# A change to a kernel

A Trainium2 kernel in raw Bass for eight cores. Each change is traced through the code before it is run; then its result is given, and at the end why.

## The inputs

From the reference program:

~~~python
D_MODEL = 1024
BATCH = 8
SEQ = 4096
DEPTH = 1
D_MIX = D_MODEL
D_CONV = D_MIX // 2
D_RNN = D_MIX - D_CONV
N_RNN_HEADS = 8
RNN_HEAD_DIM = D_RNN // N_RNN_HEADS
CONV_WIDTH = 31
RNN_CONV_WIDTH = 4
RG_C = 8.0
D_FF = ((8 * D_MODEL // 3 + 127) // 128) * 128
N_SUBLAYERS = 3
MACARON_W = 0.5
EPS = 1e-6
kernel_name = "hymba_style_conformer_rglru_macaron_adaln_block"
def setup_inputs(seed: int = 0) -> dict:
    key = jax.random.key(seed)
    ks = jax.random.split(key, 32)
    f32 = jnp.float32
    L = DEPTH
    nrm = lambda k, shape, s: jax.random.normal(k, shape, f32) * s
    gain = lambda k, shape: 1.0 + 0.05 * jax.random.normal(k, shape, f32)
    a0 = jax.random.uniform(ks[20], (L, D_RNN), f32, 0.9, 0.999)
    s = a0 ** (1.0 / RG_C)
    lru_lambda = jnp.log(s) - jnp.log1p(-s)
    return {
        "x": jax.random.normal(ks[0], (BATCH, SEQ, D_MODEL), f32),
        "c": jax.random.normal(ks[1], (BATCH, D_MODEL), f32),
        "w_mod": nrm(ks[2], (L, D_MODEL, 3 * N_SUBLAYERS * D_MODEL), 0.5 * D_MODEL ** -0.5),
        "b_mod": nrm(ks[3], (L, 3 * N_SUBLAYERS * D_MODEL), 0.02),
        "g_ffn1": gain(ks[4], (L, D_MODEL)),
        "w_ffn1_in": nrm(ks[5], (L, D_MODEL, 2 * D_FF), D_MODEL ** -0.5),
        "w_ffn1_out": nrm(ks[6], (L, D_FF, D_MODEL), D_FF ** -0.5),
        "g_mix": gain(ks[7], (L, D_MODEL)),
        "w_in": nrm(ks[8], (L, D_MODEL, 2 * D_CONV + 2 * D_RNN), D_MODEL ** -0.5),
        "conv_w": nrm(ks[9], (L, CONV_WIDTH, D_CONV), CONV_WIDTH ** -0.5),
        "conv_b": nrm(ks[10], (L, D_CONV), 0.02),
        "ln_g": gain(ks[11], (L, D_CONV)),
        "ln_b": nrm(ks[12], (L, D_CONV), 0.02),
        "rnn_conv_w": nrm(ks[13], (L, RNN_CONV_WIDTH, D_RNN), RNN_CONV_WIDTH ** -0.5),
        "rnn_conv_b": nrm(ks[14], (L, D_RNN), 0.02),
        "w_a": nrm(ks[15], (L, N_RNN_HEADS, RNN_HEAD_DIM, RNN_HEAD_DIM), RNN_HEAD_DIM ** -0.5),
        "b_a": nrm(ks[16], (L, D_RNN), 0.02),
        "w_i": nrm(ks[17], (L, N_RNN_HEADS, RNN_HEAD_DIM, RNN_HEAD_DIM), RNN_HEAD_DIM ** -0.5),
        "b_i": nrm(ks[18], (L, D_RNN), 0.02),
        "lru_lambda": lru_lambda,
        "w_out": nrm(ks[19], (L, D_MIX, D_MODEL), D_MIX ** -0.5),
        "g_ffn2": gain(ks[21], (L, D_MODEL)),
        "w_ffn2_in": nrm(ks[22], (L, D_MODEL, 2 * D_FF), D_MODEL ** -0.5),
        "w_ffn2_out": nrm(ks[23], (L, D_FF, D_MODEL), D_FF ** -0.5),
        "w_fmod": nrm(ks[24], (D_MODEL, 2 * D_MODEL), 0.5 * D_MODEL ** -0.5),
        "b_fmod": nrm(ks[25], (2 * D_MODEL,), 0.02),
        "g_final": gain(ks[26], (D_MODEL,)),
    }
~~~

## The kernel

This version passes the check below. Parts that the changes do not touch are left out, as marked.

~~~python
import numpy as np
import concourse.bass as bass
import concourse.mybir as mybir
from contextlib import ExitStack
from concourse.bass_utils import run_bass_kernel_spmd
F32 = mybir.dt.float32
BF16 = mybir.dt.bfloat16
AF = mybir.ActivationFunctionType
ALU = mybir.AluOpType
D = 1024
DFF = 2816
SEQ = 4096
T = 512
# ... lines 14 to 16 left out
FC = 22
HK = 11
# ... lines 19 to 32 left out
M_SH1, M_SC1, M_GT1, M_SH2, M_SC2, M_GT2, M_SH3, M_SC3, M_GT3, M_SHF, M_SCF = range(0, 88, 8)
B11, B21, B22, T1, T2, T3, T4 = range(7)
NS = 8
US, OS = 66, 32
NB = 4
WSLOTS = 8
# ... lines 39 to 53 left out
ROWS = {0: [M_GT1], 1: [M_SC2, M_SH2, M_GT2], 2: [M_SC3], 3: [M_SH3], 4: [M_GT3], 5: [M_SCF], 6: [M_SHF]}
# ... lines 55 to 59 left out
        self.at = {}
# ... lines 61 to 63 left out
    def then_inc(self, sig, key, by=1):
        if self.ins is None:
            sig.n += by
            sig.at[key] = sig.n
        else:
            self.ins.then_inc(sig.sem, by)
        return self
# ... lines 71 to 74 left out
    def wait_ge(self, sig, key):
        if self.h is None:
            return
        v = sig.at[key]
        if self.met.get(sig, 0) < v:
            self.met[sig] = v
            self.h.wait_ge(sig.sem, v)
    def matmul(self, out, lhsT, rhs, start, stop, more=False):
        return Made(self.h and self.h.matmul(out, lhsT=lhsT, rhs=rhs, start=start, stop=stop, skip_group_check=more))
    def activation(self, out, in_, func, bias=0.0, scale=1.0):
        return Made(self.h and self.h.activation(out=out, in_=in_, func=func, bias=bias, scale=scale))
    def tensor_tensor(self, out, in0, in1, op):
        return Made(self.h and self.h.tensor_tensor(out=out, in0=in0, in1=in1, op=op))
    def stt(self, out, in0, scalar, in1, op0, op1, accum_out=None):
        if accum_out is None:
            return Made(self.h and self.h.scalar_tensor_tensor(out=out, in0=in0, scalar=scalar, in1=in1, op0=op0, op1=op1))
        return Made(self.h and self.h.scalar_tensor_tensor(out=out, in0=in0, scalar=scalar, in1=in1, op0=op0, op1=op1, accum_out=accum_out))
# ... lines 92 to 95 left out
    def tensor_copy(self, out, in_):
        return Made(self.h and self.h.tensor_copy(out=out, in_=in_))
# ... lines 98 to 101 left out
    def dma(self, out, in_):
        return Made(self.h and self.h.dma_start(out=out, in_=in_))
class Ring:
    def __init__(self):
        self.order, self.place, self.over = [], {}, {}
    def take(self, key):
        if key not in self.place:
# ... lines 109 to 111 left out
    def done(self, key, sig, event, slot):
        self.over[key] = (sig, event, slot)
class Norm:
    def __init__(self, key, tile, x, landed, out, scale, shift, before):
        self.key, self.tile, self.x, self.landed, self.out = key, tile, x, landed, out
        self.scale, self.shift, self.before = scale, shift, before
def build_program(n_tiles=SEQ // T):
    nc = bass.Bass("TRN2", target_bir_lowering=False)
    dt_in = lambda name, shape: nc.dram_tensor(name, shape, F32, kind="ExternalInput").ap()
    x_d = dt_in("x", [n_tiles * 512, 2 * T])
# ... lines 122 to 124 left out
    wmod_d = dt_in("wmod", [88 * 128, 1024])
# ... lines 126 to 134 left out
    row = lambda d, n: d[n * 128:(n + 1) * 128, :]
    with ExitStack() as es:
        sb = lambda name, shape, dt=F32: es.enter_context(nc.sbuf_tensor("sb_" + name, shape, dt))
        signal = lambda name: Signal(es.enter_context(nc.semaphore(name)))
        hid_t = sb("hid", [128, 44 * 512], BF16)
        half_t = sb("half", [128, 7 * 2048], BF16)
        slab_t = [sb(f"slab{i}", [128, 2048], BF16)[:] for i in range(WSLOTS)]
# ... lines 142 to 147 left out
        vecs = sb("vecs", [128, NV])[:]
        gates = sb("gates", [128, 8, 128], BF16)[:]
        modr = sb("modr", [128, 88])[:]
        modv = sb("modv", [128, 88])[:]
        gs_t = sb("gs", [128, 32])[:]
        gth_t = sb("gth", [128, 16])[:]
        lam4, lam8 = sb("lam4", [128, 4])[:], sb("lam8", [128, 4])[:]
        bah = sb("bah", [128, 8])[:]
        hst = sb("hst", [128, 4])[:]
        uh = sb("uh", [128, 12])[:]
# ... lines 158 to 164 stand in the diff
        OUTB = (1, 2, 3, 0)
        K = lambda i, n=1: ar_t[:, 1024 * i:1024 * (i + n)]
        h2 = lambda i, e: ar_t[:, 512 * (2 * i + e):512 * (2 * i + e) + 512]
        b1 = lambda i, q: ar_t[:, 256 * (4 * i + q):256 * (4 * i + q) + 256].bitcast(BF16)
        hid = lambda hf, t2, k: hid_t[:, 512 * ((2 * hf + t2) * HK + k):][:, 0:512]
        half = lambda m, k: half_t[:, 2048 * m + 512 * k:][:, 0:512]
        half_row = lambda m: half_t[:, 2048 * m:2048 * m + 2048]
        ga = lambda j: gate_t[:, 512 * (j % 2):][:, 0:512]
        gb = lambda j: gate_t[:, 1024 + 512 * (j % 2):][:, 0:512]
        gc = lambda j: gate_t[:, 2048 + 512 * (j % 2):][:, 0:512]
        ux = lambda n: ux_t[:, (T + 3) * n:(T + 3) * n + T + 3]
        XN2 = [gate_t[:, 0:1024], gate_t[:, 1024:2048], gate_t[:, 2048:3072], ux_t[:, 0:1024]]
        XN = [K(i) for i in range(4)]
# ... lines 178 to 181 left out
        col = lambda t, n: t[:, n:n + 1]
        gs = {M_SC1: gs_t[:, 0:8], M_SC2: gs_t[:, 8:16], M_SC3: gs_t[:, 16:24], M_SCF: gs_t[:, 24:32]}
        gth = {M_GT1: gth_t[:, 0:8], M_GT3: gth_t[:, 8:16]}
        eps_ap, lnh_ap = cst[:, 0:1], cst[:, 1:2]
        s_prod = signal("s_prod")
# ... lines 187 to 189 left out
        s_evict = signal("s_evict")
        s_nact = signal("s_nact")
        s_mact = signal("s_mact")
        s_gate = signal("s_gate")
        s_sums = signal("s_sums")
        s_res = signal("s_res")
        s_ndve = signal("s_ndve")
        s_mdve = signal("s_mdve")
        s_rows = signal("s_rows")
        s_first = signal("s_first")
        s_firsta = signal("s_firsta")
        s_const = signal("s_const")
        slab_in = {q: [signal(f"s_slab{q}{i}") for i in range(WSLOTS)] for q in ("sp", "pl")}
        slab_kept = [signal(f"s_kept{i}") for i in range(WSLOTS)]
        k_in = [signal(f"s_kin{i}") for i in range(18)]
        k_out = [signal(f"s_kout{i}") for i in range(18)]
        x2_in = [signal(f"s_x2in{i}") for i in range(4)]
        x2_out = [signal(f"s_x2out{i}") for i in range(4)]
        cx_in = [signal(f"s_cxin{i}") for i in range(5)]
# ... lines 209 to 214 left out
        ring = Ring()
# ... lines 216 to 218 left out
        summing = lambda s: s in (0, 1, 4)
        by_dve = summing
        up_w = lambda s: "w1i" if s < 4 else "w2i"
# ... lines 222 to 227 stand in the diff
            return Norm((s, "e%d" % p, i), 2 * p + i, xs, x2_in if i else k_in[0:4],
                        [xs[f // 2][:, 512 * (f % 2):512 * (f % 2) + 512] for f in range(8)], M_SCF, M_SHF, None)
        def norms(s):
            out = []
            if s < NS - 1:
                nxt, pr = s + 1, (s + 1) % 4
                msc, msh = (M_SC1, M_SH1) if nxt < 4 else (M_SC3, M_SH3)
                for t2 in range(2):
                    rows_ = ((B11, B21), (T1, B22))[t2]
                    out.append(Norm((s, "f", t2), 2 * pr + t2, XN2 if t2 else XN, x2_in if t2 else k_in[0:4],
# ... lines 238 to 260 left out
        S, DD = [K(12), K(14)], K(16)[:, 0:512].bitcast(BF16)
# ... lines 262 to 324 left out
        def slab_source(key):
# ... lines 326 to 341 left out
            return "pl" if s == 0 else "sp", row((w_src if s == 0 else w_scr)[nm], r + key[2]), 2048
        def kept_place(key):
            kind, s = key[0], key[1]
            if kind == "i":
                return row(w_scr[up_w(s)], key[2])[:, 0:2048]
            if kind == "o":
                w = 512 * (KG[key[3]][1] - KG[key[3]][0])
                return row(w_scr[dn_w(s)], 3 * key[2] + key[3])[:, 0:w]
            nm, r = {"glu": ("win", 4), "ux": ("win", 0), "uy": ("win", 2), "dcw": ("dcw", 0), "wout": ("wout", 0)}[kind]
# ... lines 351 to 358 stand in the diff
            q.wait_ge(sig, event)
            if ("k", old) in kept_at:
                q.wait_ge(slab_kept[n % WSLOTS], old)
        def kept_before(key):
            kind, s = key[0], key[1]
            if kind == "i":
# ... lines 365 to 367 left out
                raw, sums = ("i", base, key[2], 0), ("i", 4 if base else 1, key[2], 1)
# ... lines 369 to 383 left out
        def weight_sums(q, s, j):
            key, src = ("i", s, j, 1), ("i", s, j, 0)
            i, made = ring.place[src] % WSLOTS, slab_t[ring.place[key] % WSLOTS]
            slab_free(q, ring.place[key])
            q.wait_ge(slab_in["pl" if casting(s) else "sp"][i], src)
            blk = lambda n: slab_t[i][:, 512 * n:512 * n + 512]
            out = lambda n: made[:, 512 * n:512 * n + 512]
            a21, a11, a12, a22 = (blk(n) for n in range(4))
            q.tensor_tensor(out(0), a21, a22, ALU.add).then_inc(s_sums, ("s1",) + key)
            q.tensor_tensor(out(2), a11, a21, ALU.subtract)
            q.wait_ge(s_sums, ("s1",) + key)
            q.tensor_tensor(out(1), out(0), a11, ALU.subtract).then_inc(s_sums, ("s2",) + key)
            q.wait_ge(s_sums, ("s2",) + key)
            q.tensor_tensor(out(3), a12, out(1), ALU.subtract).then_inc(s_sums, key)
        def tensor_program(pe):
# ... lines 399 to 401 left out
            def side(name, sig, event):
                b = SIDE[turn[0] % 3]
                turn[0] += 1
                if b in over:
                    pe.wait_ge(*over[b])
                over[b] = (sig, event)
                side_bank[name] = b
                return b
            def slab(key):
                i = ring.take(key)
                who = slab_source(key)[0]
                if who == "dve":
                    pe.wait_ge(s_sums, key)
                else:
                    pe.wait_ge(slab_in[who][i], key)
                return slab_t[i]
            def product(s, j, name, b, m, first):
# ... lines 419 to 422 left out
                w = slab(("i", s, j, part))
                for k in range(4):
                    got = pe.matmul(bank(b), w[:, 128 * (c + k):128 * (c + k) + 128], half(m, k), first and k == 0, k == 3, not first)
                return got
            def p_a(s, j):
                b = XB[j % 3]
                if b in over:
# ... lines 430 to 466 stand in the diff
            def p_e(s, j):
                pe.wait_ge(*copied("c0", s, j))
                product(s, j, "S4", ZB, B22, False).then_inc(s_prod, ("e", s, j))
            def first_sums(t2, b):
                pe.wait_ge(s_first, ("d", t2))
                pe.matmul(bank(b), ones, DD[:, 0:512], True, False)
# ... lines 473 to 483 stand in the diff
                            w = slab(("i", 0, j, 0))
                            for e in range(2):
# ... lines 486 to 491 stand in the diff
                        pe.wait_ge(s_firsta if e else s_first, ("raw", 0, j, e))
                        for k in range(8):
                            pe.wait_ge(s_firsta, ("h0", 1, k))
# ... lines 495 to 510 stand in the diff
                for u in range(8):
                    if t == GLU[u]:
                        c, i = divmod(u, 2)
                        w = slab(("glu", p, c))
                        o = side((p, "gg", u), s_mact, (p, "gg", u))
                        pe.wait_ge(s_nact, ((BESIDE[p] - 1, "m", i), "h", 7))
                        for k in range(8):
                            got = pe.matmul(bank(o), w256(w, k, 128), hb(i, k), k == 0, k == 7)
                        got.then_inc(s_mix, (p, "gg", u))
                        o = side((p, "gv", u), s_mdve, (p, "u", u))
                        for k in range(8):
                            got = pe.matmul(bank(o), w256(w, k, 0), hb(i, k), k == 0, k == 7)
# ... lines 523 to 525 left out
                for k_ in range(8):
                    c, n = divmod(k_, 2)
                    if t == RUN[k_]:
                        w = slab(("ux", p, c // 2))
                        o = side((p, "ux", k_), s_mact, (p, "ux", k_))
                        for k in range(8):
                            got = pe.matmul(bank(o), w256(w, k, 128 * (c % 2)), hb(n, k), k == 0, k == 7)
# ... lines 533 to 574 left out
                for u in range(16):
                    if t == COUT[u]:
# ... lines 577 to 582 left out
                        for k in range(8):
                            rhs = yc_tile(i, k) if k < 4 else yr_tile(2 * (k - 4) + i)
                            got = pe.matmul(bank(o), w256(w, k, 128 * e), rhs, k == 0, k == 7)
# ... lines 586 to 598 left out
            for s in range(NS):
                for j in range(first_j(s), FC):
                    at[0] = slot_of(s, 3 * j)
# ... lines 602 to 607 left out
                    slot(s, 3 * j + 1)
                    p_c(s, j)
# ... lines 610 to 615 stand in the diff
                last = s == NS - 1
                blocks = [(fc, t2, e, slice(0, T)) for fc in range(4) for t2 in range(2) for e in range(2)]
# ... lines 618 to 620 left out
                for o, (fc, t2, e, cs) in enumerate(blocks):
                    b = OUTB[o % 4]
                    pe.wait_ge(*over[b])
                    over[b] = (s_res, (s, o))
                    n = 0
                    for g, (k0, k1) in enumerate(KG):
                        w, nk = slab(("o", s, fc, g)), k1 - k0
                        for hf in range(2):
                            for k in range(k0, k1):
                                if o == 0:
# ... lines 631 to 635 left out
                                    if n == 21:
                                        pe.wait_ge(s_gate, ("hd", s, FC - 1))
                                        pe.wait_ge(s_gate, ("hb", s, FC - 1))
                                if n == 11:
                                    slot(s, US + 2 * o)
                                got = pe.matmul(bank(b), w[:, 128 * ((hf if e == 0 else 3 - hf) * nk + k - k0):][:, 0:128], hid(hf, t2, k), n == 0, n == 21)
                                n += 1
                    got.then_inc(s_out, (s, o))
                    slot(s, US + 2 * o + 1)
                    if last or o % 4 == 3:
                        if not last or e == 1:
                            for g in range(3):
                                ring.done(("o", s, fc, g), s_out, (s, o), at[0])
# ... lines 649 to 656 stand in the diff
        cx = lambda c: (K(11), K(15), half_row(T2).bitcast(F32), half_row(T3).bitcast(F32), half_row(T4).bitcast(F32))[c % 5]
        def final_pe(pe, i, side):
            o = side(("end", i), s_nact, ("end", i, "ln"))
            pe.wait_ge(s_ndve, ("end", i, "d"))
            pe.matmul(bank(o), ones, DD[:, 0:512], True, False)
            pe.matmul(bank(o), ones, DD[:, 512:1024], False, True).then_inc(s_stat, ("end", i))
        def final_act(act, i):
            for f, d in ((0, 0), (1, 1), (2, 1), (3, 1)):
                act.wait_ge(s_res, (NS - 1, 8 * i + 2 * f + 1))
                if f == 0:
                    act.wait_ge(s_ndve, (chain[-1].key, "d") if i == 0 else ("end", 0, "d"))
# ... lines 668 to 680 left out
        def final_dve(dve, i):
# ... lines 682 to 689 left out
            dve.tensor_tensor(DD, S[0], S[1], ALU.add).then_inc(s_ndve, ("end", i, "d"))
            dve.wait_ge(s_nact, ("end", i, "r"))
            for f in range(4):
                dve.tensor_tensor(two(final_x[i][f]), two(final_x[i][f]), twice(rbuf, 512), ALU.mult).then_inc(s_ndve, ("end", i, "x", f))
        def scalar_program(act):
            def u_copies(s, j):
                b = XB[j % 3]
                act.wait_ge(s_prod, ("a", s, j))
                if j > first_j(s):
                    act.wait_ge(s_evict, ("ga", s, j - 1))
# ... lines 700 to 706 stand in the diff
                    act.wait_ge(s_gate, ("hb", s, j - 2))
                elif s > 0 and all_norms[s - 1][3] is not None:
                    if all_norms[s - 1][3].key[1][0] == "e":
                        for f in range(4):
                            act.wait_ge(x2_out[f], (all_norms[s - 1][3].key, f))
                    act.wait_ge(s_nact, (all_norms[s - 1][3].key, "h", 7))
# ... lines 713 to 725 stand in the diff
            def first_act():
                act.wait_ge(s_crow, "in")
                act.activation(K(17), K(17), AF.Silu).then_inc(s_firsta, "crow")
                for t2 in range(2):
                    x, land = (XN2, x2_in) if t2 else (XN, k_in)
                    for f, d in ((0, 0), (1, 1), (2, 1), (3, 1)):
                        act.wait_ge(land[f], ("x", t2, f))
                        if f > 1:
                            act.wait_ge(s_first, ("s%d" % (f - 1), t2))
                        elif t2 and f == 0:
                            act.wait_ge(s_first, ("d", 0))
                        act.activation(S[d], x[f], AF.Square).then_inc(s_firsta, ("sq", t2, f))
                    r = rbuf
# ... lines 739 to 745 stand in the diff
                        act.wait_ge(s_vecs, "in")
# ... lines 747 to 778 stand in the diff
                for u in range(8):
                    if t == GLU[u] + 1:
# ... lines 781 to 783 left out
                        act.activation(h2(13, u % 2), bank(side_bank[p, "gg", u]), AF.Tanh, 0.0, 0.5).then_inc(s_mact, (p, "gg", u))
# ... lines 785 to 905 left out
        def vector_program(dve):
# ... lines 907 to 914 left out
            def one_less(p, b):
                dve.wait_ge(s_mact, (p, "a2", b, 1))
                dve.tensor_scalar(K(14, 2), K(14, 2), 1.0, ALU.subtract, -1e-18, ALU.min).then_inc(s_mdve, (p, "m1", b))
            def copies(s, j, name):
                if name == "c0":
                    dve.wait_ge(s_prod, ("b", s, j))
                    dve.wait_ge(s_gate, ("hb", s, j - 2))
                    dve.tensor_copy(gc(j), bank(ZB)).then_inc(s_gate, ("c0", s, j))
                else:
                    dve.wait_ge(s_prod, ("c", s, j))
                    dve.wait_ge(s_gate, ("hb", s, j - 2))
                    dve.tensor_copy(gb(j), bank(XB[j % 3])).then_inc(s_gate, ("gb0", s, j))
            def hide_b(s, j):
# ... lines 928 to 939 stand in the diff
                    t2, fc, e = o // 8, o // 2 % 4, o % 2
                    x, land, key = final_x[t2][fc], k_in[4 + 4 * t2 + fc], (s, t2, fc)
                else:
                    i = 4 + 2 * (fc % 2) + t2
                    x, land, key = K(i), k_in[i], (s, t2, fc)
                g, b = gth[M_GT1 if s < 4 else M_GT3], OUTB[o % 4]
                dve.wait_ge(s_out, (s, o))
                dve.wait_ge(land, key)
                dve.wait_ge(s_rows, ("half", M_GT1 if s < 4 else M_GT3))
                v = x[:, 512 * e:512 * e + 512]
                dve.stt(v, bank(b), col(g, 2 * fc + e), v, ALU.mult, ALU.add).then_inc(s_res, (s, o))
            def mod_row(m, q, buf):
                dve.stt(buf, buf, 1.0, K(17), ALU.mult, ALU.mult, col(modr, m + q)).then_inc(s_rows, ("r", m + q))
# ... lines 953 to 964 left out
            def late_rows(s, t):
                rows_ = [(m, q) for m in ROWS.get(s, []) for q in range(8)]
# ... lines 967 to 973 left out
            def first_dve():
# ... lines 975 to 987 left out
                def x_sums(t2):
# ... lines 989 to 991 left out
                    dve.wait_ge(s_first, ("s1", t2))
                    dve.tensor_tensor(S[0], S[0], S[1], ALU.add).then_inc(s_first, ("s2", t2))
                    dve.wait_ge(s_firsta, ("sq", t2, 3))
                    dve.wait_ge(s_first, ("s2", t2))
                    if t2:
                        dve.wait_ge(s_stat, ("x", 0))
                    dve.tensor_tensor(DD, S[0], S[1], ALU.add).then_inc(s_first, ("d", t2))
                def x_scale(t2):
                    x = XN2 if t2 else XN
                    dve.wait_ge(s_firsta, ("r", t2))
# ... lines 1002 to 1013 stand in the diff
                x_scale(0)
                for q in range(2, 8):
# ... lines 1016 to 1057 stand in the diff
                    if t == GLU[u] + 1:
                        dve.wait_ge(s_mact, (p, "gg", u))
                        dve.wait_ge(s_mix, (p, "gv", u))
                        if u >= 2:
                            dve.wait_ge(ut_out[u % 2], (p, u - 2))
                        dve.stt(b1(12, u % 2), h2(13, u % 2), 1.0, bank(side_bank[p, "gv", u]), ALU.add, ALU.mult).then_inc(s_mdve, (p, "u", u))
# ... lines 1064 to 1177 left out
            for s in range(NS):
                j0 = first_j(s)
                for j in range(j0, FC):
# ... lines 1181 to 1187 left out
                    elif by_dve(s):
                        weight_sums(dve, s, j + 1)
# ... lines 1190 to 1192 left out
                    slot(s, 3 * j + 1)
                    if j > j0:
                        hide_b(s, j - 1)
# ... lines 1196 to 1201 stand in the diff
                add_x(s, FC - 1)
                hide_b(s, FC - 1)
                hide_a(s, FC - 1)
                for o in range(16):
# ... lines 1206 to 1209 left out
                    if s < NS - 1 and by_dve(s + 1) and o == 15:
                        weight_sums(dve, s + 1, 0)
# ... lines 1212 to 1214 left out
        ROW0 = lambda s: 3 * NB + 8 if s == 0 else 5 if s in MIXER else 0
        def sync_program(sp, ahead):
            def first_loads():
                sp.dma(vecs, vecs_d[:, :]).then_inc(s_vecs, "in", 16)
# ... lines 1219 to 1232 stand in the diff
                if who != "sp":
                    return
                i = n % WSLOTS
                slab_free(sp, n)
                for old in kept_before(key):
                    sp.wait_ge(slab_kept[ring.place[old] % WSLOTS], old)
                sp.dma(slab_t[i][:, 0:w], src).then_inc(slab_in["sp"][i], key, 16)
            def keep(key):
                i = ring.place[key] % WSLOTS
# ... lines 1242 to 1287 left out
            def load_res(s, t2, f):
# ... lines 1289 to 1294 left out
                else:
# ... lines 1296 to 1302 left out
                    else:
                        sp.wait_ge(s_first, ("hid", 1, NB - 1))
                if s >= 4:
                    sp.wait_ge(*stored_mix[tile, f])
                sp.dma(K(i), row(x_d if s < 4 else xm_d, 4 * tile + f)).then_inc(k_in[i], (s, t2, f), 16)
            def rows_in(s, t):
                rows_ = [(m, q) for m in ROWS.get(s, []) for q in range(8)]
                n = t - ROW0(s)
                if 0 <= n < len(rows_):
                    m, q = rows_[n]
                    if n >= 4:
# ... lines 1314 to 1320 stand in the diff
                    else:
                        sp.wait_ge(s_nact, (all_norms[s - 1][0].key, "h", 7))
                    sp.dma(K(n % 4), row(wmod_d, m + q)).then_inc(k_in[n % 4], ("row", m + q), 16)
# ... lines 1324 to 1407 left out
        def pool_program(pool, ahead):
            def cast(n):
                key = ring.order[n]
                who, src, w = slab_source(key)
                if who != "pl":
                    return
                i = n % WSLOTS
                slab_free(pool, n)
                pool.dma(slab_t[i][:, 0:w], src).then_inc(slab_in["pl"][i], key, 16)
# ... lines 1417 to 1441 left out
            def slot(s, t):
# ... lines 1443 to 1456 left out
                if s == 1 and t == 40:
                    pool.dma(gates, gates_d[:, :].rearrange("p (c n) -> p c n", c=8)).then_inc(s_gates, "in", 16)
                for w in range(4):
                    n = all_norms[s][w]
                    if n is not None and n.key[1][0] == "e":
                        for f in range(4):
                            if t == min(US + NORM_AT[s][w] + 9 + (f + 1) // 2, US + OS - 1):
# ... lines 1464 to 1476 stand in the diff
                    slot(s, t)
            for i in range(2):
                for f in range(4):
                    pool.wait_ge(s_nact, ("end", i, "h", 2 * f + 1))
                    pool.dma(row(y_d, 4 * (2 * 3 + i) + f), final_x[i][f]).then_inc(k_out[4 + 4 * i + f], ("end", i, f), 16)
# ... lines 1482 to 1506 left out
    col = lambda v, n: f(v).reshape(n, 128).T
    x = f(inputs["x"]); c = f(inputs["c"])
    S = n_tiles * T
# ... lines 1510 to 1592 left out
~~~

## The check

Each version is built for the chip and then run in the instruction-level simulator with its race detector on. The run must end, and the outputs must be finite and agree with the reference within bounds. A version can fail by a data race, a semaphore race, a deadlock, NaN or inf, wrong values, a read of memory that it has not written, or a refusal by the build. The simulator fills memory that was never written with NaN and refuses most reads of bytes that still belong to an earlier tile. The race detector takes semaphore waits and drains, with what follows from them, as order. Queue order serves between TensorE's matmuls and transposes, except in the row-tile case below; on another engine it does not order a compute instruction's write after an earlier compute instruction's read, whatever the distance. It also counts as data races, when nothing orders them, two engines on one PSUM bank and 32-partition quadrant, reads included; two matmuls from different row tiles of one tiling mode into one bank and quadrant; and two Pool instructions in which different Q7 cores both read or both write the same 16 partitions, the cores being counted from each operand's start partition. A wait on an engine's compute instruction covers its earlier compute instructions. Most reads of SBUF or PSUM bytes last written under another tensor's name are refused, padding included.

## Change 1, to the kernel above

~~~diff
--- before.py
+++ after.py
@@ -158,7 +158,7 @@
         cst = sb("cst", [128, 2])[:]
         row_gs = sb("row_gs", [128, 16])[:]
         sh16 = sb("sh16", [128, 8], BF16)[:]
-        bias_t = sb("bias", [128, 2 * NB])[:]
+        bias_t = sb("bias", [128, 2 * FC])[:]
         ps_t = es.enter_context(nc.psum_tensor("ps", [128, 8, T], F32))
         bank = lambda b: ps_t[:, b, :]
         XB, ZB, YB, SIDE = (0, 1, 2), 3, 4, (5, 6, 7)
@@ -222,6 +222,7 @@
         dn_w = lambda s: "w1o" if s < 4 else "w2o"
         first_j = lambda s: NB if s == 0 else 0
         by_vector = lambda s, j: mixer_of(s) is not None and 3 * j in BURST
+        summed = lambda s, i: (s_ndve, ("t", s - 1, i)) if s else (s_first, ("t", i))
         copied = lambda name, s, j: (s_gate if by_vector(s, j) else s_evict, (name, s, j))
         def end_norm(s, p, i):
             xs = XN2 if i else XN
@@ -351,8 +352,6 @@
             return row(w_scr[nm], r + key[2])
         def slab_free(q, n):
             if n < WSLOTS:
-                if n >= NB:
-                    q.wait_ge(s_rows, ("r", M_SH1 + n))
                 return
             old = ring.order[n - WSLOTS]
             sig, event, _ = ring.over[old]
@@ -430,37 +429,30 @@
                     pe.wait_ge(*over[b])
                 over[b] = (s_gate, ("hd", s, j))
                 if j == first_j(s):
-                    if s == 0:
-                        pe.wait_ge(s_first, "t")
-                        pe.wait_ge(s_firsta, ("h", 1, 7))
-                    else:
+                    if s > 0:
                         pe.wait_ge(s_nact, ((s - 1, "f", 0), "h", 7))
                         pe.wait_ge(s_nact, ((s - 1, "f", 1), "h", 7))
                 product(s, j, "A11", b, B11, True).then_inc(s_prod, ("a", s, j))
             def p_f(s, j):
-                if s > 0:
-                    pe.wait_ge(s_ndve, ("t", s - 1, 2))
+                pe.wait_ge(*summed(s, 2))
                 pe.wait_ge(*copied("gb0", s, j))
                 product(s, j, "S3", XB[j % 3], T3, False).then_inc(s_prod, ("f", s, j))
                 ring.done(("i", s, j, 1), s_prod, ("f", s, j), at[0])
             def p_b(s, j):
                 if ZB in over:
                     pe.wait_ge(*over[ZB])
-                if s > 0:
-                    pe.wait_ge(s_ndve, ("t", s - 1, 0))
+                pe.wait_ge(*summed(s, 0))
                 over[ZB] = (s_gate, ("z", s, j))
                 product(s, j, "S1", ZB, T1, True).then_inc(s_prod, ("b", s, j))
             def p_d(s, j):
                 pe.wait_ge(s_evict, ("y", s, j))
                 product(s, j, "A12", YB, B21, False).then_inc(s_prod, ("d", s, j))
             def p_c(s, j):
-                if s > 0:
-                    pe.wait_ge(s_ndve, ("t", s - 1, 1))
+                pe.wait_ge(*summed(s, 1))
                 pe.wait_ge(s_evict, ("y", s, j))
                 product(s, j, "S2", XB[j % 3], T2, False).then_inc(s_prod, ("c", s, j))
             def p_g(s, j):
-                if s > 0:
-                    pe.wait_ge(s_ndve, ("t", s - 1, 3))
+                pe.wait_ge(*summed(s, 3))
                 pe.wait_ge(s_gate, ("c", s, j))
                 product(s, j, "A22", XB[j % 3], T4, False).then_inc(s_prod, ("g", s, j))
                 ring.done(("i", s, j, 0), s_prod, ("g", s, j), at[0])
@@ -473,11 +465,9 @@
                 pe.matmul(bank(b), ones, DD[:, 512:1024], False, True).then_inc(s_stat, ("x", t2))
             def first_columns():
                 first_sums(0, 7)
-                for js in ((0, 1, 2), (3,)):
+                for js in ((0, 1), (2, 3)):
                     if 3 in js:
-                        first_sums(1, 6)
                         pe.wait_ge(s_firsta, ("ln", 0))
-                        pe.wait_ge(s_firsta, ("ln", 1))
                     for k in range(8):
                         pe.wait_ge(s_firsta, ("h0", 0, k))
                         for j in js:
@@ -486,6 +476,9 @@
                                 got = pe.matmul(bank(2 * j + e), up_block(w, k, e), h0(0, k), k == 0, k == 7)
                                 if k == 7:
                                     got.then_inc(s_prod, ("first", 0, j, e))
+                pe.wait_ge(s_first, ("raw", 0, 0, 0))
+                first_sums(1, 0)
+                pe.wait_ge(s_firsta, ("ln", 1))
                 for j in range(NB):
                     w = slab(("i", 0, j, 0))
                     for e in range(2):
@@ -495,16 +488,18 @@
                             got = pe.matmul(bank(2 * j + e), up_block(w, k, e), h0(1, k), k == 0, k == 7)
                         got.then_inc(s_prod, ("first", 1, j, e))
                         over[2 * j + e] = (s_firsta if e else s_first, ("raw", 1, j, e))
+                for j in range(NB):
+                    shifts(j, 3 * NB - 1)
+            def shifts(j, t):
+                w = slab(("i", 0, j, 0))
                 pe.wait_ge(s_rows, "sh16")
-                pe.wait_ge(*over[SIDE[0]])
-                for j in range(NB):
-                    w = slab(("i", 0, j, 0))
-                    for e in range(2):
-                        for k in range(8):
-                            got = pe.matmul(bank(SIDE[0])[:, 2 * j + e:2 * j + e + 1], up_block(w, k, e), sh16[:, k:k + 1], k == 0, k == 7)
-                    ring.done(("i", 0, j, 0), s_prod, ("bias",), 3 * NB - 1)
-                got.then_inc(s_prod, ("bias",))
-                over[SIDE[0]] = (s_first, "bias")
+                o = side(("shift", j), s_gate, ("shift", j))
+                for e in range(2):
+                    for k in range(8):
+                        got = pe.matmul(bank(o)[:, e:e + 1], up_block(w, k, e), sh16[:, k:k + 1], k == 0, k == 7)
+                got.then_inc(s_prod, ("shift", j))
+                if j < NB:
+                    ring.done(("i", 0, j, 0), s_prod, ("shift", j), t)
             def mixer_slot(p, t):
                 hb = lambda n, k: b1(8 + 2 * n + k // 4, k % 4)
                 w256 = lambda w, k, o: w[:, 256 * k + o:256 * k + o + 128]
@@ -610,6 +605,8 @@
                     if j > first_j(s):
                         p_g(s, j - 1)
                     slot(s, 3 * j + 2)
+                    if s == 0:
+                        shifts(j, at[0])
                     p_e(s, j)
                 at[0] = slot_of(s, US)
                 p_f(s, FC - 1)
@@ -649,8 +646,12 @@
             for i in range(2):
                 final_pe(pe, i, side)
         side_bank = {}
-        h0 = lambda t2, k: hid_t[:, 512 * (22 + 8 * t2 + k):][:, 0:512]
+        b12_row = hid_t[:, 512 * 22:512 * 26]
+        h0 = lambda t2, k: b12_row[:, 512 * k:512 * k + 512] if t2 and k < 4 else half((B22 if t2 else (B11, B21)[k // 4]), k % 4)
         up_block = lambda w, kc, e: w[:, 128 * ((1 + kc // 4 if e == 0 else 3 * (kc // 4)) * 4 + kc % 4):][:, 0:128]
+        sh_place = lambda q: ((K(13), k_in[13]), (K(15), k_in[15]), (half_row(T2).bitcast(F32), cx_in[2]), (half_row(T3).bitcast(F32), cx_in[3]),
+                              (half_row(T4).bitcast(F32), cx_in[4]), (K(13), k_in[13]), (K(15), k_in[15]),
+                              (hid_t[:, 512 * 4:512 * 8].bitcast(F32), cx_in[0]))[q]
         raw = lambda t2, j, e: h2(4 + 4 * t2 + j, e)
         yc_tile = lambda i, c: b1(9 + i, c)
         yr_tile = lambda k: b1(13, k) if k < 4 else b1(8, k - 4)
@@ -700,7 +701,9 @@
                 act.activation(bank(YB), bank(b), AF.Copy).then_inc(s_evict, ("y", s, j))
             def silu_b(s, j):
                 act.wait_ge(s_gate, ("z", s, j))
-                act.activation(gb(j), gb(j), AF.Silu).then_inc(s_evict, ("gb1", s, j))
+                if s == 0:
+                    act.wait_ge(s_gate, ("shift", j))
+                act.activation(gb(j), gb(j), AF.Silu, 0.0 if s else col(bias_t, 2 * j)).then_inc(s_evict, ("gb1", s, j))
             def copy_c(s, j):
                 act.wait_ge(s_prod, ("b", s, j))
                 if j - 2 >= first_j(s):
@@ -713,13 +716,15 @@
                 elif s > 0 and all_norms[s - 1][1] is not None:
                     act.wait_ge(s_nact, (all_norms[s - 1][1].key, "h", 7))
                 elif s == 0:
-                    act.wait_ge(s_firsta, ("h", 1, 7))
+                    act.wait_ge(s_firsta, ("h0", 1, 7))
                 act.activation(gc(j), bank(ZB), AF.Copy).then_inc(s_evict, ("c0", s, j))
             def silu_a(s, j):
                 act.wait_ge(s_prod, ("d", s, j))
                 if j - 2 >= first_j(s):
                     act.wait_ge(s_gate, ("hd", s, j - 2))
-                act.activation(ga(j), bank(YB), AF.Silu).then_inc(s_evict, ("ga", s, j))
+                if s == 0:
+                    act.wait_ge(s_gate, ("shift", j))
+                act.activation(ga(j), bank(YB), AF.Silu, 0.0 if s else col(bias_t, 2 * j)).then_inc(s_evict, ("ga", s, j))
             def copy_b(s, j):
                 act.wait_ge(s_prod, ("c", s, j))
                 act.activation(gb(j), bank(XB[j % 3]), AF.Copy).then_inc(s_evict, ("gb0", s, j))
@@ -739,7 +744,7 @@
                     act.wait_ge(s_stat, ("x", t2))
                     if t2:
                         act.wait_ge(s_first, ("x", 0, 3))
-                    act.activation(r, bank(7 - t2), AF.Ln, eps_ap, 1.0 / D).then_inc(s_firsta, ("ln", t2))
+                    act.activation(r, bank(0 if t2 else 7), AF.Ln, eps_ap, 1.0 / D).then_inc(s_firsta, ("ln", t2))
                     act.wait_ge(s_firsta, ("ln", t2))
                     act.activation(r, r, AF.Exp, 0.0, -0.5).then_inc(s_firsta, ("r", t2))
                     if t2 == 0:
@@ -747,32 +752,23 @@
                         act.activation(lam4, vecs[:, V_LAM:V_LAM + 4], AF.Exp, 0.0, -1.0).then_inc(s_firsta, "lam0")
                         act.wait_ge(s_firsta, "lam0")
                         act.activation(lam4, lam4, AF.Ln, 1.0).then_inc(s_firsta, "lam")
+                    for f in range(8):
+                        act.wait_ge(s_first, ("x", t2, f // 2))
+                        act.wait_ge(s_rows, ("sc1", f))
+                        act.activation(h0(t2, f), x[f // 2][:, 512 * (f % 2):][:, 0:512], AF.Copy, 0.0, col(row_gs, f)).then_inc(s_firsta, ("h0", t2, f))
                     if t2 == 0:
-                        for f in range(8):
-                            act.wait_ge(s_first, ("x", t2, f // 2))
-                            act.wait_ge(s_rows, ("sc1", f))
-                            act.activation(h0(t2, f), x[f // 2][:, 512 * (f % 2):][:, 0:512], AF.Copy, 0.0, col(row_gs, f)).then_inc(s_firsta, ("h0", t2, f))
-                for f in range(8):
-                    act.wait_ge(s_first, ("x", 1, f // 2))
-                    act.activation(h0(1, f), XN2[f // 2][:, 512 * (f % 2):][:, 0:512], AF.Copy, 0.0, col(row_gs, f)).then_inc(s_firsta, ("h0", 1, f))
+                        for j in range(2):
+                            raw_copy(0, j)
+                for j in range(2, NB):
+                    raw_copy(0, j)
                 for j in range(NB):
-                    act.wait_ge(s_prod, ("first", 0, j, 1))
-                    act.activation(raw(0, j, 1), bank(2 * j + 1), AF.Copy).then_inc(s_firsta, ("raw", 0, j, 1))
-                act.wait_ge(s_rows, ("v", M_SH1))
-                act.wait_ge(s_rows, ("v", M_SC1))
-                affine = [(t2, f) for t2 in range(2) for f in range(8)]
-                for n, (t2, f) in enumerate(affine):
-                    rows_ = ((B11, B21), (T1, B22))[t2]
-                    x = XN2 if t2 else XN
-                    act.activation(half(rows_[f // 4], f % 4), x[f // 2][:, 512 * (f % 2):][:, 0:512], AF.Identity,
-                                   col(modv, M_SH1 + f), col(gs[M_SC1], f)).then_inc(s_firsta, ("h", t2, f))
-                    if n % 4 == 1:
-                        j = n // 4
-                        act.wait_ge(s_prod, ("first", 1, j, 1))
-                        act.activation(raw(1, j, 1), bank(2 * j + 1), AF.Copy).then_inc(s_firsta, ("raw", 1, j, 1))
+                    raw_copy(1, j)
+            def raw_copy(t2, j):
+                act.wait_ge(s_prod, ("first", t2, j, 1))
+                act.activation(raw(t2, j, 1), bank(2 * j + 1), AF.Copy).then_inc(s_firsta, ("raw", t2, j, 1))
             def first_gate(n):
                 t2, j = divmod(n, NB)
-                act.wait_ge(s_first, "bias")
+                act.wait_ge(s_gate, ("shift", j))
                 act.wait_ge(s_first, ("raw", t2, j, 0))
                 act.activation(raw(t2, j, 0), raw(t2, j, 0), AF.Silu, col(bias_t, 2 * j)).then_inc(s_firsta, ("silu", t2, j))
             def mixer_slot(p, t):
@@ -928,12 +924,18 @@
                 hf, k = divmod(j, HK)
                 dve.wait_ge(s_evict, ("gb1", s, j))
                 dve.wait_ge(s_gate, ("c", s, j))
-                dve.tensor_tensor(hid(hf, 1, k), gc(j), gb(j), ALU.mult).then_inc(s_gate, ("hb", s, j))
+                if s == 0:
+                    dve.stt(hid(hf, 1, k), gc(j), col(bias_t, 2 * j + 1), gb(j), ALU.add, ALU.mult).then_inc(s_gate, ("hb", s, j))
+                else:
+                    dve.tensor_tensor(hid(hf, 1, k), gc(j), gb(j), ALU.mult).then_inc(s_gate, ("hb", s, j))
             def hide_a(s, j):
                 hf, k = divmod(j, HK)
                 dve.wait_ge(s_prod, ("g", s, j))
                 dve.wait_ge(s_evict, ("ga", s, j))
-                dve.tensor_tensor(hid(hf, 0, k), bank(XB[j % 3]), ga(j), ALU.mult).then_inc(s_gate, ("hd", s, j))
+                if s == 0:
+                    dve.stt(hid(hf, 0, k), bank(XB[j % 3]), col(bias_t, 2 * j + 1), ga(j), ALU.add, ALU.mult).then_inc(s_gate, ("hd", s, j))
+                else:
+                    dve.tensor_tensor(hid(hf, 0, k), bank(XB[j % 3]), ga(j), ALU.mult).then_inc(s_gate, ("hd", s, j))
             def add_out(s, o):
                 fc, t2, e = o // 4, o // 2 % 2, o % 2
                 if s == NS - 1:
@@ -1002,12 +1004,18 @@
                     for f in range(4):
                         dve.tensor_tensor(two(x[f]), two(x[f]), twice(rbuf, 512), ALU.mult).then_inc(s_first, ("x", t2, f))
                 def sc_row(q):
-                    n = 4 + q % 4
                     dve.wait_ge(s_firsta, "crow")
-                    dve.wait_ge(slab_in["sp"][n], ("row", M_SC1 + q))
-                    mod_row(M_SC1, q, slab_t[n].bitcast(F32))
+                    dve.wait_ge(k_in[4 + q], ("row", M_SC1 + q))
+                    mod_row(M_SC1, q, K(4 + q))
                     dve.wait_ge(s_rows, ("r", M_SC1 + q))
                     dve.stt(col(row_gs, q), col(modr, M_SC1 + q), col(row_gs, 8 + q), col(vecs, V_G1 + q), ALU.add, ALU.mult).then_inc(s_rows, ("sc1", q))
+                def sh_row(q):
+                    buf, land = sh_place(q)
+                    dve.wait_ge(land, ("row", M_SH1 + q))
+                    mod_row(M_SH1, q, buf)
+                def raw_copy(t2, j):
+                    dve.wait_ge(s_prod, ("first", t2, j, 0))
+                    dve.tensor_copy(raw(t2, j, 0), bank(2 * j)).then_inc(s_first, ("raw", t2, j, 0))
                 x_sums(0)
                 sc_row(0)
                 sc_row(1)
@@ -1016,42 +1024,47 @@
                     sc_row(q)
                 dve.wait_ge(s_rows, ("sc1", 7))
                 dve.tensor_copy(gs[M_SC1], row_gs[:, 0:8]).then_inc(s_rows, ("v", M_SC1))
+                raw_copy(0, 0)
                 x_sums(1)
+                raw_copy(0, 1)
                 x_scale(1)
-                for j in range(NB):
-                    dve.wait_ge(s_prod, ("first", 0, j, 0))
-                    dve.tensor_copy(raw(0, j, 0), bank(2 * j)).then_inc(s_first, ("raw", 0, j, 0))
+                raw_copy(0, 2)
+                raw_copy(0, 3)
                 dve.wait_ge(s_firsta, "lam")
                 dve.tensor_scalar(lam8, lam4, -8.0, ALU.mult).then_inc(s_rows, "lam8a")
                 dve.wait_ge(s_rows, "lam8a")
                 dve.tensor_scalar(lam4, lam4, -4.0, ALU.mult).then_inc(s_rows, "lam8")
-                for q in range(8):
-                    n = 4 + q % 4
-                    dve.wait_ge(slab_in["sp"][n], ("row", M_SH1 + q))
-                    mod_row(M_SH1, q, slab_t[n].bitcast(F32))
+                for q in range(5):
+                    sh_row(q)
+                dve.wait_ge(s_firsta, ("h0", 1, 7))
+                token_sums("t0", 0)
+                token_sums("t0", 1)
+                raw_copy(1, 0)
+                for q in range(5, 8):
+                    sh_row(q)
                 mod_vector(M_SH1)
                 dve.wait_ge(s_rows, ("m", M_SH1))
                 dve.tensor_copy(sh16, modv[:, M_SH1:M_SH1 + 8]).then_inc(s_rows, "sh16")
+                for j in range(1, NB):
+                    raw_copy(1, j)
+                weight_sums(dve, 0, NB)
                 for j in range(NB):
-                    dve.wait_ge(s_prod, ("first", 1, j, 0))
-                    dve.tensor_copy(raw(1, j, 0), bank(2 * j)).then_inc(s_first, ("raw", 1, j, 0))
-                weight_sums(dve, 0, NB)
-                dve.wait_ge(s_firsta, ("h", 1, 7))
-                token_sums("t0", 0)
-                token_sums("t0", 1)
-                dve.wait_ge(s_prod, ("bias",))
-                dve.tensor_copy(bias_t, bank(SIDE[0])[:, 0:2 * NB]).then_inc(s_first, "bias")
+                    shift_copy(j)
+            def shift_copy(j):
+                dve.wait_ge(s_prod, ("shift", j))
+                dve.tensor_copy(bias_t[:, 2 * j:2 * j + 2], bank(side_bank["shift", j])[:, 0:2]).then_inc(s_gate, ("shift", j))
             def token_sums(name, n):
-                sig, key = (s_first, lambda i: "t" if i == 3 else (name, i)) if name == "t0" else (s_ndve, lambda i: ("t", name, i))
+                sig, key = (s_first, lambda i: ("t", i)) if name == "t0" else (s_ndve, lambda i: ("t", name, i))
                 for i, (o, a, b) in list(enumerate(((T1, T1, B11), (T2, B22, T1), (T3, T2, B11), (T4, B21, T2))))[2 * n:2 * n + 2]:
                     if i:
                         dve.wait_ge(sig, key(0 if i == 1 else 1))
-                    dve.tensor_tensor(half_row(o), half_row(a), half_row(b), ALU.subtract).then_inc(sig, key(i))
+                    in0 = b12_row if name == "t0" and i == 0 else half_row(a)
+                    dve.tensor_tensor(half_row(o), in0, half_row(b), ALU.subtract).then_inc(sig, key(i))
             def first_hide(n):
                 t2, j = divmod(n, NB)
                 dve.wait_ge(s_firsta, ("silu", t2, j))
                 dve.wait_ge(s_firsta, ("raw", t2, j, 1))
-                dve.wait_ge(s_first, "bias")
+                dve.wait_ge(s_gate, ("shift", j))
                 dve.stt(hid(0, t2, j), raw(t2, j, 1), col(bias_t, 2 * j + 1), raw(t2, j, 0), ALU.add, ALU.mult).then_inc(s_first, ("hid", t2, j))
             def mixer_slot(p, t):
                 for u in range(8):
@@ -1196,6 +1209,8 @@
                     if by_vector(s, j):
                         copies(s, j, "gb0")
                     slot(s, 3 * j + 2)
+                    if s == 0:
+                        shift_copy(j)
                     if j > j0:
                         hide_a(s, j - 1)
                 add_z(s, FC - 1)
@@ -1219,14 +1234,15 @@
                 sp.dma(K(17), crow_d[:, :]).then_inc(s_crow, "in", 16)
                 for f in range(4):
                     sp.dma(XN[f], row(x_d, f)).then_inc(k_in[f], ("x", 0, f), 16)
-                for n, m in enumerate([M_SC1 + q for q in range(8)] + [M_SH1 + q for q in range(8)]):
-                    i = 4 + n % 4
-                    if n == 4:
-                        for f in range(4):
-                            sp.dma(XN2[f], row(x_d, 4 + f)).then_inc(x2_in[f], ("x", 1, f), 16)
-                    if n >= 4:
-                        sp.wait_ge(s_rows, ("r", (M_SC1 + n - 4) if n < 12 else (M_SH1 + n - 12)))
-                    sp.dma(slab_t[i].bitcast(F32), row(wmod_d, m)).then_inc(slab_in["sp"][i], ("row", m), 16)
+                for q in range(8):
+                    sp.dma(K(4 + q), row(wmod_d, M_SC1 + q)).then_inc(k_in[4 + q], ("row", M_SC1 + q), 16)
+                for f in range(4):
+                    sp.dma(XN2[f], row(x_d, 4 + f)).then_inc(x2_in[f], ("x", 1, f), 16)
+                for q in range(8):
+                    buf, land = sh_place(q)
+                    if q in (5, 6):
+                        sp.wait_ge(s_rows, ("r", M_SH1 + q - 5))
+                    sp.dma(buf, row(wmod_d, M_SH1 + q)).then_inc(land, ("row", M_SH1 + q), 16)
             def bring(n):
                 key = ring.order[n]
                 who, src, w = slab_source(key)
@@ -1314,7 +1330,6 @@
                         a, b = rows_[n - 4]
                         sp.wait_ge(s_rows, ("r", a + b))
                     elif s == 0:
-                        sp.wait_ge(s_firsta, ("h", 0, 7))
                         sp.wait_ge(s_firsta, ("h0", 0, 7))
                     elif all_norms[s - 1][2] is not None:
                         sp.wait_ge(s_nact, (all_norms[s - 1][2].key, "h", 7))
@@ -1464,13 +1479,10 @@
                                 store_end(n, f, w % 2)
             pool.wait_ge(s_vecs, "in")
             first = [n for n in ahead.get(-1, [])]
-            for n in first[:NB]:
-                if n == 1:
-                    pool.wait_ge(k_in[3], ("x", 0, 3))
-                elif n > 1:
-                    pool.wait_ge(s_rows, ("r", M_SC1 + (1, 4)[n - 2]))
-                cast(n)
-            for n in first[NB:]:
+            paced = [None, (k_in[4], ("row", M_SC1)), (k_in[6], ("row", M_SC1 + 2)), (k_in[8], ("row", M_SC1 + 4)), (x2_in[1], ("x", 1, 1)), (k_in[13], ("row", M_SH1))]
+            for i, n in enumerate(first):
+                if i < len(paced) and paced[i]:
+                    pool.wait_ge(*paced[i])
                 cast(n)
             for s in range(NS):
                 for t in range(3 * first_j(s), US + OS):
~~~

### Trace

1. The hunks in order:
   - `bias_t` grows from 2*NB to 2*FC columns (8 to 44).
   - `summed` picks `s_ndve` or `s_first` keys.
   - `slab_free` loses its `s_rows` wait.
   - `p_a`, `p_f`, `p_b`, `p_c` and `p_g` wait for sums in stage 0.
   - `first_columns` runs (0,1) then (2,3), and the second statistic moves to bank 0.
   - `shifts(j)` uses the side banks and `s_gate` key ("shift", j).
   - `h0` moves into half rows B11, B21, B22 and `b12_row`. `sh_place` names the row buffers.
   - ACT adds bias to its Silu calls. `raw_copy` replaces the affine pass, and the Ln bank changes.
   - DVE: `hide_a` and `hide_b` add bias, the rows move, `token_sums` takes B12 from `hid_t`, and `shift_copy` appears.
   - SP gets new row destinations, `rows_in` drops one wait, and Pool gets a new pacing list.

2. Algebra. Tokens now carry no shift: `h0` is x·r·`row_gs`. The sums are T1 = B12−B11, T2 = B22−T1, T3 = T2−B11 and T4 = B21−T2, as before. The product is linear, so every output lacks exactly W·shift. `shifts` forms that from `sh16` with the same `up_block` that served the first columns, gate e=0 into column 2j and value e=1 into 2j+1. `silu_a` and `silu_b` add column 2j; `hide_a` and `hide_b` add 2j+1 before the multiply. The largest index is 2·21+1 = 43, inside 44 columns. Could `b12_row` hold the wrong half? `h0(1,k)` puts k<4 there and k≥4 in B22, while `token_sums` takes `b12_row` only for i=0 of "t0". The values agree.

3. `h0` storage. `b12_row` is hid indices 22..25, which is `hid(1,0,0..3)`, used for j = 11..14. `hide_a(0,11)` overwrites it only after `s_prod` ("g",0,11), and PE reached that after its `h0(1,k)` matmuls and after `summed`. B11 is read by `p_a(0,4)` without a new wait, but PE waited `("h0",0,k)` for all k in `first_columns`. B22 is covered by the `("h0",1,k)` waits. `p_b`, `p_c`, `p_f` and `p_g` wait ("t",0), ("t",1), ("t",2), ("t",3). No read precedes its writer.

4. Row buffers. SC1 rows land in K(4)..K(11), and raw(0,j) then reuses K(4..7), raw(1,j) K(8..11). DVE has waited ("sc1",7) before its first `raw_copy`. ACT's copies follow `h0(0,f)`, which waited ("sc1",f). SH1 rows use K(13), K(15), T2, T3, T4, then K(13) and K(15) again, then hid indices 4..7. For q=5, `sp.wait_ge(s_rows, ("r", M_SH1 + 0))` covers the reader; q=6 likewise. Is T2 overwritten by the sums while its row is live? DVE runs `sh_row(0..4)` first, and the write of T2 follows a wait on ("t",0), a later DVE completion that covers the earlier instructions. T3 and T4 wait ("t",1). T1 held no row. Indices 4..7 are first rewritten by `hide_a(0,4)` onward, after the "m" wait. Whether omitted lines use K(13) or K(15) early cannot be seen; the printed S is K(12) and K(14), and DD the first half of K(16).

5. PSUM in the first phase. Pass (0,1) fills banks 0..3. Pass (2,3) fills 4..7, and bank 7 held the first statistic; `pe.wait_ge(s_firsta, ("ln", 0))` precedes it. Bank 0 is reused by `first_sums(1, 0)` after ("raw",0,0,0), and PE waits ("ln",1) before writing it again. Each second-pass bank waits raw 0 for its own j and e. The two columns in `shifts` are consecutive groups in one bank. The Trainium skill says a `first_mm` clears bits and not data, so finished column 0 survives the start on column 1.

6. Side banks. `shifts(0)` takes bank 5, 1 takes 6, 2 takes 7, and 3 takes 5 again. The first three wait on `over`, set to raw(1,2,1), raw(1,3,0), raw(1,3,1). j=3 waits `s_gate` ("shift",0), which DVE gives in its own loop. In the main loop j waits the use three turns earlier, already copied. PE writes and DVE reads of a bank are therefore ordered.

7. Cycle in the first phase? PE's second statistic needs ("d",1), which DVE forms after `raw_copy(0,0)`, ready from pass one. ACT's `raw_copy(0,0)` and `(0,1)` come before its second squares and need pass one only. ACT's Ln 1 needs PE past pass two, which needs slabs 2 and 3, paced on k_in[6] and k_in[8]; SP issues both unconditionally. ACT copies 2 and 3 after `h0(1,·)`, and PE's second pass reaches banks 4..7 after that. SP stalls at q=5 until DVE finishes row 0, which needs only data already issued. Pool's last pace, k_in[13], comes before that stall. `weight_sums(0,4)` uses ring places 4 and 5, below WSLOTS, so no freeing is needed.

8. Cycle in the main loop? ACT `silu_a(0,j)` waits ("shift",j). PE issues `shifts(j)` after `p_c(j)` and `p_g(j-1)`; neither waits for `ga(j)` in the printed lines. DVE reaches `shift_copy(j)` after `hide_b(j-1)`, which needs "gb1" j−1. If ACT ran `silu_a(j)` before `silu_b(j-1)`, the three would lock. The call order on ACT is left out. `silu_b(j-1)` needs only z(j−1), which `p_b(j)` itself awaits through `over[ZB]`, and `p_d(j)` leads to `silu_a(j)`, so the earlier place is available, but the calls are unseen. The same omission covers the slots of `first_gate` and `first_hide`. No printed line closes a loop.

9. Reads of `bias_t`. `hide_b` waits "gb1" from ACT, which waited ("shift",j); `hide_a` waits "ga" the same way; `first_gate` and `first_hide` wait directly. `stt` has one PSUM input, one SBUF tensor and an fp32 [128,1] scalar, which is legal, as is the ACT bias pointer.

10. Removed waits. The `slab_free` guard protected rows in slabs 4..7, which no longer hold rows. ("h",0,7) in `rows_in` guarded XN, whose last reader is now `h0(0,7)`, still awaited. `copy_c` waits ("h0",1,7) before gate_t, where XN2 lives, is overwritten. `ring.done` for j<NB now names ("shift", j), that slab's last reader; for later j, `p_g(j)` follows `shifts(j)`.

11. Semaphores. k_in[13] and k_in[15] get a second DMA only after DVE consumed the first. Pool waits for 16 on k_in[13], a value only the first DMA can complete. `s_gate` ("shift", j) is raised by DVE alone. cx_in keeps its later counts if the omitted cx loads are on SP too; this is not visible.

12. Weighing. No fault follows from the printed lines. The riskiest new access is ACT's read of `bias_t` in `silu_a`, closed by `act.wait_ge(s_gate, ("shift", j))`; the same wait is the likeliest source of a hang through unseen ACT order. The forecast is a pass, with deadlock as the main alternative.

Verdict before the run: it passes the check (chance of passing: 66 in 100).

### Result

The version passed the check.

## Why change 1 passed

A near version failed with a data race:

~~~text
RaceCondition: Single-core race (core 0)
WRITE(sb_half) without proper synchronization with prior op READ(sb_half) which is PE instruction #93, but this WRITE is only synchronized with PE instructions through #68.
Prior Instruction I-2564 :  PE Matmult out=[dt.float32@ps_set+1536:[[4096, 128], [1, 512]]] in=[dt.bfloat16@sb_half_set+6144:[[14336, 128], [1, 512]], dt.bfloat16@sb_slab1_set:[[2048, 128], [1, 128]]] start_tensor_calc=True stop_tensor_calc=False tile_size=(128, 128) tile_position=(0, 0) 
[cut]
~~~

From that version to this one:

~~~diff
--- before.py
+++ after.py
@@ -647,5 +647,6 @@
                 final_pe(pe, i, side)
         side_bank = {}
-        h0 = lambda t2, k: half(((B11, B21), (T1, B22))[t2][k // 4], k % 4)
+        b12_row = hid_t[:, 512 * 22:512 * 26]
+        h0 = lambda t2, k: b12_row[:, 512 * k:512 * k + 512] if t2 and k < 4 else half((B22 if t2 else (B11, B21)[k // 4]), k % 4)
         up_block = lambda w, kc, e: w[:, 128 * ((1 + kc // 4 if e == 0 else 3 * (kc // 4)) * 4 + kc % 4):][:, 0:128]
         sh_place = lambda q: ((K(13), k_in[13]), (K(15), k_in[15]), (half_row(T2).bitcast(F32), cx_in[2]), (half_row(T3).bitcast(F32), cx_in[3]),
@@ -1058,5 +1059,6 @@
                     if i:
                         dve.wait_ge(sig, key(0 if i == 1 else 1))
-                    dve.tensor_tensor(half_row(o), half_row(a), half_row(b), ALU.subtract).then_inc(sig, key(i))
+                    in0 = b12_row if name == "t0" and i == 0 else half_row(a)
+                    dve.tensor_tensor(half_row(o), in0, half_row(b), ALU.subtract).then_inc(sig, key(i))
             def first_hide(n):
                 t2, j = divmod(n, NB)
~~~

The easiest place to break was the Strassen token sums starting while PE still read block B12. `token_sums("t0", 0)` writes T1 after only `dve.wait_ge(s_firsta, ("h0", 1, 7))`. That wait covers ACT's fill of `h0(1, k)`, not PE's second-pass matmuls, which also need it. Here `h0(1, 0..3)` lives in `b12_row`, hid blocks 22 to 25, and the first subtraction reads `in0 = b12_row`. T1 is then a plain output that PE does not read until `p_b` waits for ("t", 0).

The near version kept B12 in T1 and subtracted in place. Its message fits. `sb_half` offset 6144 is 3 × 2048, which is T1; `ps` offset 1536 is bank 3, so j=1, e=1, and the start flag makes it k=0. The printed loops give 2 + 32 + 32 + 2 = 68 PE instructions up to the second statistic, whose result ACT awaits before `h0(1, 7)`. After it come 16 matmuls for j=0, eight for j=1, e=0, then #93. The writer is cut from the message, but among the printed lines only the T1 subtraction fits: DVE knows PE through #68 from its wait for ("h0", 1, 7), and it next waits for PE in `raw_copy(1, 0)`, after the sums.

The rule, from the check's statement, is that a write needs a wait covering earlier reads on another engine. The kernel before the change kept its `h0` wholly in `hid_t`, apart from T1.

On a chip. No chip run of this version is shown, and a pass in the simulator leaves that open.

The trace in hindsight. The forecast was right. Steps 2 and 3 touch the deciding storage but never ask whether writing T1 could overtake PE's reads of block B12. Their conclusions are that values agree and "No read precedes its writer". Three statements in other steps are false, none of them deciding. Step 1 lists `p_a` among the products that wait for sums in stage 0, but `p_a` lost its stage 0 waits and gained none, as step 3 says. Step 8 says that `silu_b(j-1)` needs only z(j−1), but in stage 0 it also waits for ("shift", j-1), which DVE gives before `hide_b(j-1)`. Step 9 gives `stt` one PSUM input, which holds for `hide_a` only: in `hide_b` both tensors, `gc(j)` and `gb(j)`, are in SBUF. Step 12 named `bias_t` as the riskiest access, while the near run failed on T1. Step 8 rested on ACT's left-out call order, step 4 on possible unseen uses of K(13) and K(15), step 7 on an assumed ring order (places 4 and 5), and step 11 on unseen cx loads. The pass settles in the simulator the doubts of steps 4, 8 and 11: no lock, no conflict and no semaphore race.

To carry over. When an operand is moved into a buffer that a later in-place step overwrites, check that the overwrite waits for the last reader on every engine; a wait for the operand's producer does not cover the readers.
